# A change to a kernel

A Trainium2 kernel in Tile. Each change is traced through the code before it is run; then its result is given, and at the end why.

## The inputs

From the reference program:

~~~python
D_MODEL = 1024
BATCH = 1
SEQ = 512
DEPTH = 1
GRID_W = 64
D_MIX = D_MODEL
EPS = 1e-6
CONV_W = 256
CONV_K = 3
NA_HEADS = 4
NA_DH = 64
NA_W = NA_HEADS * NA_DH
NA_KH = 8
NA_KW = 16
GDN_HEADS = 4
GDN_DK = 128
GDN_DV = 128
GDN_W = GDN_HEADS * GDN_DV
GDN_CONV_K = 3
GDN_CHUNK = 64
GDN_QKV = 2 * GDN_HEADS * GDN_DK + GDN_W
IN_SPLITS = (CONV_W, CONV_W, CONV_W, NA_W, NA_W, NA_W, GDN_QKV, GDN_W, 2 * GDN_HEADS, 2 * GDN_HEADS)
D_IN = 3 * CONV_W + 3 * NA_W + GDN_QKV + GDN_W + 4 * GDN_HEADS
N_GROUPS = 4
EXPERTS_PER_GROUP = 8
N_EXPERTS = N_GROUPS * EXPERTS_PER_GROUP
TOP_K = 2
D_EXPERT = 512
MOE_BLOCK = 256
CHUNK = 64
HEAD_DIM = 64
N_HEADS_FOX = 8
N_HEADS_CHUNK = 8
WIDTH_FOX = N_HEADS_FOX * HEAD_DIM
WIDTH_CHUNK = N_HEADS_CHUNK * HEAD_DIM
LEFT_CHUNKS = 8
BAND_CHUNKS = LEFT_CHUNKS + 1
REL_CLIP = 128
Q_BLOCK = 128
D_FF = 2816
CONV_WIDTH = 3
LN_EPS = 1e-5
N_MOD = 6
PROJ_COLS = sum(PROJ_SIZES)
_drawn_inputs = setup_inputs
def setup_inputs(seed=0):
    out = dict(first_inputs(seed))
    for name, value in second_inputs(seed + 1).items():
        if name != "x":
            out[name + "_2"] = value
    return out
def setup_inputs(seed=0):
    import zlib
    import numpy as np
    out = dict(_drawn_inputs(seed))
    spreads = {}
    factors = {'norm_mix_w': 4.857,
     'norm_ffn_w': 15.078,
     'na_rpb': 50.373,
     'gdn_a_log': 2.99,
     'gdn_norm_w': 41.841,
     'router_group_b': 64.0,
     'router_expert_b': 64.0,
     'rel_bias_2': 5.837,
     'conv_b_2': 8.0,
     'b_ada_2': 6.537,
     'ln1_b_2': 5.416,
     'ln2_b_2': 5.681}
    for name, (base, spread) in spreads.items():
        noise = np.random.default_rng([zlib.crc32(name.encode()), seed]).standard_normal(out[name].shape)
        drawn = base * np.exp(spread * noise) if base else spread * noise
        out[name] = __import__('jax').numpy.asarray(drawn.astype(out[name].dtype))
    for name, factor in factors.items():
        out[name] = (out[name] * factor).astype(out[name].dtype)
    return out
~~~

## The kernel

This version passes the check below. Parts that the changes do not touch are left out, as marked.

~~~python
import math
from contextlib import ExitStack, contextmanager
import concourse.bass as bass
import concourse.tile as tile
from concourse import bass_utils, mybir
from concourse._compat import with_exitstack
F32 = mybir.dt.float32
F32R = mybir.dt.float32r
BF16 = mybir.dt.bfloat16
I32 = mybir.dt.int32
AF = mybir.ActivationFunctionType
OP = mybir.AluOpType
AX = mybir.AxisListType
P = 128
T = 512
D = 1024
KT = D // P
NTT = T // P
NEG = -1.0e30
CAP = 64
NE = 32
NS, NS2, NS3 = 3, 5, 2
XLAG = 2
NPRE = 4
NOV = 2
NSG = NE - NPRE - NOV
NB = NSG + 2 * NOV
# ... lines 28 to 34 stand in the diff
          3: [(1, 0, 1, 0), (1, 1, 1, 1), (1, 1, 1, 1)],
          1: [(1, 1, 0, 4)]}
SEQ1 = ("S0 B0 S1 M0 B1 R0 S2 M1 C0 s s B2 R1 S3 M2 C1 s s B3 R2 " + "a " * 9 + "M3 C2 R3 C3 s s s s " + "A b " * 9 + "B d " * 9 +
        "w " + "D " * 9)
W2A = (8, 9, 10)
SHARE = 3
WB = 4
LEAD = 12.0
LA = 4
AE = (0, 0, 1, 1)
QB, PTB, NCB = 12, 4, 4
NR = T // CAP - 1
# ... lines 47 to 56 left out
def order_tiles(spec):
    c, out = {}, []
    for ch in spec:
        i = c[ch] = c.get(ch, -1) + 1
        out.append(("g", "kqv".index(ch), i) if ch in "kqv" else ("c", i // 3, i % 3) if ch == "c" else (ch, i, 0))
# ... lines 62 to 65 left out
for _name, _w in (("c", 8), ("c2", 8), ("nmix", 8), ("nffn", 8), ("bada", 48), ("bada2", 48), ("conva", 6),
# ... lines 67 to 79 left out
class Plan:
    def __init__(self):
        self.st, self.now, self.at = [], 0.0, {}
    def add(self, prio, gen, after=0.0):
        self.st.append([prio, len(self.st), self.now + after, gen, ()])
        self.st.sort(key=lambda s: s[:2])
    def done(self, name, after=0.0):
        self.at[name] = self.now + after
    def run(self):
        while self.st:
            best, soon = None, 1e9
            for s in self.st:
                if any(n not in self.at for n in s[4]):
                    continue
                r = max([s[2]] + [self.at[n] for n in s[4]])
# ... lines 95 to 98 left out
            if best is None:
# ... lines 100 to 102 left out
            c = next(best[3], None)
            if c is None:
                self.st.remove(best)
            elif isinstance(c[0], str):
# ... lines 107 to 110 left out
def run_all(*gens):
    for g in gens:
        for _ in g:
            pass
@with_exitstack
def kernel_body(ctx: ExitStack, tc: tile.TileContext, a: dict, out, dbg=None, stop=99):
    nc = tc.nc
    PSUM = bass.MemoryType.PSUM
    def open_pool(name, stack=None, **kw):
        s = ExitStack() if stack is None else stack
# ... lines 121 to 127 left out
    def nm(s):
        uid[0] += 1
        return f"{s}_{uid[0]}"
    def bank():
        return ps.tile([P, 512], F32, tag="b", name=nm("b"))
    def wtile(src, pool=None, tag="ws"):
        kw = {"xs": {"bufs": 2}, "kg": {"bufs": 1}, "we": {"bufs": NE4}}.get(tag, {})
        t = (pool or stream).tile([P, 2048], F32, tag=tag, name=nm(tag), **kw)
        n = 1
        for x in src.shape[1:]:
            n *= x
        v = t[:, :n]
        if len(src.shape) == 4:
            v = v.rearrange("p (a b c) -> p a b c", a=src.shape[1], b=src.shape[2])
        elif len(src.shape) == 3:
            v = v.rearrange("p (a b) -> p a b", a=src.shape[1])
        nc.sync.dma_start(v, src)
        return v
    def mm(o, l, r, start, stop):
        nc.tensor.matmul(o, l, r, start=start, stop=stop)
    def stt(o, i0, s, i1, op0, op1, **kw):
        return nc.vector.scalar_tensor_tensor(o, i0, s, i1, op0=op0, op1=op1, **kw)
    def tt(o, i0, i1, op, eng=None):
        (eng or nc.vector).tensor_tensor(o, i0, i1, op)
    def ts_(o, i0, s1, s2, op0, op1=None, eng=None):
        if op1 is None:
            (eng or nc.vector).tensor_scalar(o, i0, s1, None, op0=op0)
        else:
            (eng or nc.vector).tensor_scalar(o, i0, s1, s2, op0=op0, op1=op1)
    def f32v(x):
        return x.bitcast(F32)
    ENG = (mybir.EngineType.PE, mybir.EngineType.DVE, mybir.EngineType.Activation)
    def order(i, before):
        tc.add_manual_dep(i, before.name, mybir.DependencyInfo(mybir.DependencyClass.NoSync, mybir.DependencyReason.DATA),
                          reason="order of issue")
    @contextmanager
    def in_order(chain=True, ENG=ENG):
        traced = nc.cur_bb.bb.instructions
        last = traced[-1]
        yield
        n = next(k for k in reversed(range(len(traced))) if traced[k] is last) + 1
        prev = {}
        for i in reversed(traced[:n]):
            if i.engine in ENG and i.engine not in prev:
                prev[i.engine] = i
                if len(prev) == len(ENG):
                    break
        for i in traced[n:]:
            if i.engine in ENG:
                if i.engine in prev:
                    order(i, prev[i.engine])
                if chain:
                    prev[i.engine] = i
    def dump(name, ap):
        if dbg is not None:
            dbg(name, ap)
    NT8 = range(KT)
# ... lines 185 to 193 left out
    def col(n, i=None, w=1):
        s, e = _COLS[n]
        return cols[:, s:e] if i is None else cols[:, s + i:s + i + w]
# ... lines 197 to 204 left out
    def row_dram(colv, n, pool, scale=1.0):
        tp = bank()
        nc.tensor.transpose(tp[0:n, 0:colv.shape[0]], colv, ident)
# ... lines 208 to 212 left out
    class QSum:
        def __init__(self, n):
            self.o, self.i, self.n = bank(), 0, n
# ... lines 216 to 230 left out
    class RunSum:
        def __init__(self, pool, n):
            self.acc = pool.tile([P, T], F32, name=nm("acc"))
            self.prev, self.i, self.n = None, 0, n
        def add(self, t):
            self.i += 1
            if self.i == self.n:
                self.last = t
            elif self.i == 2:
                tt(self.acc, self.prev, t, OP.add, nc.gpsimd)
            elif self.i > 2:
                tt(self.acc, self.acc, t, OP.add, nc.gpsimd)
            self.prev = t
        def cols(self):
            return tok_cols([self.acc, self.last])
    def square(pool, t):
        s_ = pool.tile([P, T], F32, tag="sq", name=nm("sq"), bufs=3)
        nc.scalar.activation(s_, t, AF.Square)
        return s_
    def rsqrt(o, i, scale, eps):
        ts_(o, i, scale, eps, OP.mult, OP.add)
        nc.scalar.activation(o, o, AF.Sqrt)
        nc.vector.reciprocal(o, o)
    def rsqrt_n(o, i, scale, eps):
        x = small.tile(list(o.shape), F32, tag="nrx", name=nm("nrx"))
        t = small.tile(list(o.shape), F32, tag="nrt", name=nm("nrt"))
        ts_(x, i, scale, eps, OP.mult, OP.add)
        ts_(o.bitcast(I32), x.bitcast(I32), -0.5, float(0x5f3759df), OP.mult, OP.add)
        for _ in range(3):
# ... lines 260 to 262 left out
    def split(hi, lo, src, leng=None):
        nc.scalar.copy(hi, src)
        tt(lo, src, f32v(hi), OP.subtract, leng)
    class Act:
        def __init__(self, pool, n, tag, bufs):
            self.hi, self.lo = [], []
            for _ in range(n):
                self.hi.append(pool.tile([P, T], F32R, tag=tag, name=nm(tag), bufs=bufs))
                self.lo.append(pool.tile([P, T], F32R, tag=tag, name=nm(tag), bufs=bufs))
    def wsplit(pool, src, shape, bufs, leng=None):
        wh = pool.tile([P] + list(shape), F32R, tag="wh", name=nm("wh"), bufs=bufs)
        wl = pool.tile([P] + list(shape), F32R, tag="wl", name=nm("wl"), bufs=bufs)
        split(wh, wl, src, leng)
# ... lines 276 to 290 left out
    def proj_N(o, act, wh, wl, k, n):
        for j in range(NTT):
            s = slice(j * P, (j + 1) * P)
# ... lines 294 to 296 left out
    def log1p_exp_neg_abs(o, y, pool, tag):
        sh = list(y.shape)
# ... lines 299 to 301 left out
        ts_(t2, t1, 2.0, None, OP.add)
# ... lines 303 to 305 left out
        ts_(t3, t2, 1.0 / 17, 1.0 / 15, OP.mult, OP.add)
        for n in (13, 11, 9, 7, 5, 3, 1):
            tt(t3, t3, t2, OP.mult)
            ts_(t3, t3, 1.0 / n, None, OP.add)
# ... lines 310 to 312 left out
    def c2(name, shape=(P, T), dt=F32):
        return CN.tile(list(shape), dt, tag="t2", name=nm(name), bufs=8)
    def c4(name, shape, dt=F32R):
        return c4p[1].tile(list(shape), dt, tag="w4", name=nm(name), bufs=2 * NW)
    def csplit(src, shape, leng=None):
        wh, wl = c4("wh", shape), c4("wl", shape)
        split(wh, wl, src, leng)
# ... lines 320 to 334 left out
    def ada(pool, wname, mod, b, w=None):
        w = wtile(a[wname][b]) if w is None else w
# ... lines 337 to 358 left out
    class Heap:
        @staticmethod
        def tile(shape, dt, tag=None, name=None, bufs=None):
            return ht(tag or name, dt)
# ... lines 363 to 373 left out
    def begin_front():
# ... lines 375 to 380 left out
        def ada_dma(b):
            ada_w[b] = wtile(a["wada"][b])
# ... lines 383 to 394 left out
        def slab_split(i):
            for m in range(2):
                w0[m, i] = [ht("w0", F32R).rearrange("p (k f) -> p k f", k=4) for _ in range(2)]
# ... lines 398 to 408 left out
        for k in NT8:
# ... lines 410 to 437 left out
        for j in NT8:
# ... lines 439 to 473 left out
            ada_next.append((wn_, md, b, wtile(a[wn_][b]) if wn_ != "c2" else None))
# ... lines 475 to 477 left out
        for _ in range(n):
# ... lines 479 to 494 left out
    def nat_out():
# ... lines 496 to 504 left out
        for jp in range(2):
            nv = ht("nv").rearrange("p (j f) -> p j f", j=2)
            for i in range(2):
                src = nvd[:, 16 * (2 * jp + i):16 * (2 * jp + i) + 16, :].rearrange("r c f -> c r f")
# ... lines 509 to 535 left out
        nc.scalar.activation(o, src, AF.Copy, scale=taps[1])
# ... lines 537 to 597 left out
    def na_units():
# ... lines 599 to 601 left out
        def finish(x):
# ... lines 603 to 611 left out
            for t in range(t0, t1 + 1):
                d_, s_ = PT[t][:, (i - first[t]) * P:(i - first[t] + 1) * P], tp[:, (t - t0) * P:(t - t0 + 1) * P]
# ... lines 614 to 635 left out
        for h in range(4):
# ... lines 637 to 639 left out
            PT = [ht("PT") for _ in range(4)]
            for i in range(4):
# ... lines 642 to 652 left out
                pend.append((h, i, t0, t1, sp, den, PT))
# ... lines 654 to 665 left out
    hs = [{} for _ in range(4)]
# ... lines 667 to 679 left out
    def prep(h):
        C = hs[h]
# ... lines 682 to 692 left out
        gm = [ht4("gm") for _ in range(2)]
# ... lines 694 to 696 left out
        for d, r in ((0, "LE"), (1, "LT")):
# ... lines 698 to 702 left out
            dd.append(dec)
# ... lines 704 to 707 left out
        dd.append(ht4("dec"))
# ... lines 709 to 721 left out
        for r in range(15, 0, -1):
# ... lines 723 to 725 left out
            tt(X[:, 0:r, r:16], X[:, 0:r, r:16], v, OP.subtract, nc.gpsimd)
# ... lines 727 to 729 left out
        for j, x in enumerate((X, XT)):
            i_ = nc.sync.dma_start(blocks16(xd[h % 2][j]), x)
            order(i_.ins, st["dma"])
# ... lines 733 to 743 left out
    def levels(h):
        C = hs[h]
        for n in ("L16", "L32", "L64"):
            bt = []
            for d in range(2):
# ... lines 749 to 753 left out
                bt.append(BT)
                yield 0.94, L_A * d
            for d in range(2):
# ... lines 757 to 761 left out
                tt(x, x, o.rearrange("p (c j) -> p c j", c=4), OP.subtract)
# ... lines 763 to 771 left out
        C["Y"] = [C["X"][0], C["XT"][1]]
        del C["G"], C["X"], C["XT"]
        plan.done("L%d" % h)
    def scan(h):
        C = hs[h]
        Y = C["Y"]
# ... lines 778 to 781 left out
        for step in range(4):
            W = []
            for d in range(2):
# ... lines 785 to 796 left out
                W.append((d, c, q_, rhs))
            yield 0.46, L_S
            V = []
            for d, c, q_, rhs in W:
                mm(q_[1], Y[d][:, c], rhs, True, True)
# ... lines 802 to 806 left out
                V.append(vw)
            yield 0.46, L_S
            for (d, c, q_, _), vw in zip(W, V):
                Sn = None
                if step < 3:
                    kd = F1.tile([P, P], F32, tag="kd", name=nm("kd"), bufs=2)
                    ts_(kd, kn[h][:, c], ekd[:, d, c, h:h + 1], 0.0, OP.mult, OP.add, nc.gpsimd)
# ... lines 814 to 842 left out
    def norm(h):
# ... lines 844 to 849 left out
        yg[h] = c2("yg")
        stt(yg[h], tp, col("gnorm"), zs[h], OP.mult, OP.mult)
        yield 0.94, 0.0
    def chain(*gs):
        for g_ in gs:
            yield from g_
# ... lines 856 to 864 left out
    def kqv(kind, h, o):
# ... lines 866 to 869 left out
        if nat is not None:
# ... lines 871 to 873 left out
    def dense():
        nat_out()
        for m, (t, x, y) in enumerate(TILES):
# ... lines 877 to 898 left out
            if m == len(TILES) - 2:
                st["wo"] = wtile(a["w_outT"][0])
# ... lines 901 to 904 left out
            elif t == "c":
                post_conv(x, y, o)
            elif t == "z":
# ... lines 908 to 910 left out
            elif t == "g":
# ... lines 912 to 916 left out
    def na_all():
        yield from need("m%d" % ORD.rindex("n"))
        yield 0.0, 2.0
        for _ in na_units():
            yield 1.5, L_NA
    with in_order(False, (mybir.EngineType.SP,)):
# ... lines 923 to 926 left out
        plan.run()
# ... lines 928 to 933 left out
    moe = ExitStack()
    stream2 = moe.enter_context(tc.tile_pool(name="stream2", bufs=NS2, reuse_waits="tile"))
    moe, M = open_pool("moe", moe)
# ... lines 937 to 940 left out
    class C2:
        @staticmethod
        def tile(shape, dt, tag=None, name=None, bufs=None):
            return c2(tag or name, shape, dt)
    K = M.tile([P, 2, NTT], F32, name="K")
    ud = dpool.tile([T, D], F32, name="ud")
    yd = dpool.tile([2 * T, D], F32, name="yd")
    rt = M.tile([P, NTT, 2, 9], BF16, name="rt")
    tokr = M.tile([P, T], F32, name="tokr")
    nc.sync.dma_start(tokr, a["tokr"].broadcast_to([P, T]))
    nc.scalar.copy(rt[:, :, :, 0:3], col("rt").rearrange("p (j i n) -> p j i n", j=NTT, i=2))
    olist = M.tile([P, P], F32, name="olist")
    oint = M.tile([P, 2, P], I32, name="oint")
    G2 = M.tile([P, D], F32, name="G2")
    pat = M.tile([P, 256], F32, name="pat")
    nc.sync.dma_start(pat, a["pat"].broadcast_to([P, 256]))
# ... lines 957 to 961 left out
    codes = M0.tile([P, NR + 2, NE], F32, name="codes")
    nc.sync.dma_start(codes.rearrange("p r e -> p (r e)"), a["codes"].broadcast_to([P, (NR + 2) * NE]))
    xt = [M.tile([P, 4, T], F32, tag="xs", name=nm("xt"), bufs=2) for _ in range(2)]
    for k in range(0, KT, 2):
        nc.sync.dma_start(xt[k // 4][:, k % 4:k % 4 + 2], a["xT"][:, k:k + 2])
    xt = [xt[k // 4][:, k % 4] for k in NT8]
# ... lines 968 to 975 left out
    def x1_turn(m):
# ... lines 977 to 979 left out
        for jp in range(2):
            src = tp[:, jp * 256:jp * 256 + 256].rearrange("p (j f) -> p j f", j=2)
            d_ = xb[:, 2 * jp:2 * jp + 2, m * P:(m + 1) * P]
            if jp or m >= KT - XLAG:
                nc.scalar.copy(d_, src)
            else:
                nc.vector.tensor_copy(d_, src)
    def rows_out(m0_, m1_):
        nc.sync.dma_start(ud.rearrange("(j p) f -> p j f", p=P)[:, :, m0_ * P:m1_ * P], xb[:, :, m0_ * P:m1_ * P])
    for m in range(KT + XLAG):
        if m < KT:
            if m % 2 == 0:
                w = st["wo"] if m == 0 else wtile(a["w_outT"][m // 2])
# ... lines 993 to 996 left out
        if m == 0:
            with in_order(False):
# ... lines 999 to 1002 left out
                for k in NT8:
# ... lines 1004 to 1026 left out
    def parts(n, x):
        r_ = small.tile([P, NTT, 2], F32, tag="prt", name=nm("prt"))
        for i in range(3):
            nc.gpsimd.tensor_copy(rt[:, :, :, n + i], r_ if i else x)
            if i < 2:
                tt(r_, r_ if i else x, rt[:, :, :, n + i], OP.subtract, nc.gpsimd)
    pls = c2("pls")
# ... lines 1034 to 1043 left out
    parts(3, rs[:, :, None].to_broadcast([P, NTT, 2]))
    dump("lg", lg)
    def s3(n, w=1, pool=M0):
        return pool.tile([P, NTT, w], F32, name=nm(n))
    def bcl(x, w):
        return x.to_broadcast([P, NTT, w])
    def first_max(vals, w, mx, oh):
        nc.vector.tensor_reduce(mx[:, :, 0], vals, axis=AX.X, op=OP.max)
        t = s3("fm", w)
        idx = s3("ix")
        io = row("iota")[:, None, :w].to_broadcast([P, NTT, w])
        tt(t, vals, bcl(mx, w), OP.is_lt)
        stt(t, t, 1000.0, io, OP.mult, OP.add)
# ... lines 1057 to 1063 stand in the diff
    ts_(pen, og, 1.0, -NEG, OP.subtract, OP.mult)
    tt(el.rearrange("p j (q e) -> p (j q) e", q=4), lg[:, :, 4:36].rearrange("p j (q e) -> p j q e", q=4),
       pen.rearrange("p j q -> p (j q)")[:, :, None].to_broadcast([P, NTT * 4, 8]), OP.add)
    m1, m2 = s3("m1"), s3("m2")
    A1, A2 = s3("A1", 32), s3("A2", 32)
    first_max(el, 32, m1, A1)
    stt(el, A1, 3.0 * NEG, el, OP.mult, OP.add)
    first_max(el, 32, m2, A2)
    Ab = M0.tile([P, NTT, 32], BF16, name="Ab")
    tt(Ab, A1, A2, OP.add)
    ltb = M0.tile([P, P], BF16, name="ltb")
# ... lines 1075 to 1084 left out
    key = s3("key", 32)
    tt(key, pr_[:, :128].rearrange("p (j e) -> p j e", j=NTT),
       row("e512")[:, None, :].to_broadcast([P, NTT, 32]), OP.add)
    for i, A in enumerate((A1, A2)):
        t = s3("kt", 32)
        tt(t, key, A, OP.mult)
        nc.vector.tensor_reduce(K[:, i, :], t, axis=AX.X, op=OP.add)
    def group(p0):
        sl = c2("slots", (P, 256))
        tt(sl.rearrange("p (b s) -> p b s", b=4), olist[:, p0:p0 + 4][:, :, None].to_broadcast([P, 4, CAP]),
           pat[:, None, 0:CAP].to_broadcast([P, 4, CAP]), OP.add)
        return make_xs(sl, 1 if p0 == NSG + 2 else 2)
    ya.close()
    c4p[0].close()
    ex_, EX = open_pool("ex", side="right")
    xg = [EX.tile([P, D], F32, name="xg%d" % h) for h in range(2)]
# ... lines 1101 to 1118 stand in the diff
                ts_(oh_[i][:, j, :w], slots[:, :w], K[:, i, j:j + 1], None, OP.is_equal)
        yield
        b = bank()[:, :2 * n].rearrange("p (h n) -> p h n", h=2)
        for h in range(nh):
            for j in range(NTT):
                for i in range(2):
                    mm(b[:, h], oh_[i][:, j, h * P:(h + 1) * P], rt[:, j, i, :n], j == 0 and i == 0, j == NTT - 1 and i == 1)
        sc = small.tile([P, 3, 2], F32, tag="sc", name=nm("sc"))
# ... lines 1127 to 1133 stand in the diff
        for h in range(nh):
            nc.gpsimd.indirect_dma_start(out=xg[h][:np_], out_offset=None, in_=ud[:, :],
                                         in_offset=bass.IndirectOffsetOnAxis(ap=gi[:np_, h:h + 1], axis=0),
                                         bounds_check=T - 1, oob_is_err=False)
        nc.vector.tensor_reduce(sc[:, 1, :nh], b[:, :nh, 3:6], axis=AX.X, op=OP.add)
        for h in range(nh):
            ts_(dg[:, h], ident, sc[:, 1, h:h + 1], None, OP.mult)
        tt(e[:, :nh], e[:, :nh], b[:, :nh, 2], OP.add)
        last[0] = stt(ri[:, :nh], sc[:, 0, :nh], -1.0, e[:, :nh], OP.add, OP.add)
        if n > 6:
# ... lines 1144 to 1156 stand in the diff
    seq, nis = list(WSEQ), [0]
    ahead, st3 = [], [None]
    def issue(src, skip=""):
        nis[0] += 1
        skip += "e" if nis[0] > 6 * NE - NLATE else ""
        i = next(i for i, c in enumerate(seq) if c not in skip)
        c = seq.pop(i)
        if c != "x":
            seq.append(c)
        pool, tag = {"s": (stream, "ws"), "t": (stream2, "ws2"), "u": (st3[0], "ws3"), "x": (M, "xs"), "k": (M, "kg"),
                     "e": (EX, "we")}[c]
        return wtile(src, pool, tag)
    def wexp(src):
        return ahead.pop(0) if ahead else issue(src)
# ... lines 1171 to 1174 left out
        return [w[0][q], w[1][q]] if q < 2 else list(w[2])
    def order_w(us_):
        for i, u in enumerate(us_):
            for q in range(2):
                yield from wreq(u, q)
            if i:
                yield from wreq(us_[i - 1], 2)
        yield from wreq(us_[-1], 2)
    def static(e):
        return lambda: [[a[n][e, q] for q in range(2)] for n in ("ew1", "ew3", "ew2")]
# ... lines 1185 to 1210 stand in the diff
        b = [bank(), bank()]
        for kh in range(2):
            w1, w3 = [wexp(x) for x in wreq(u, kh)]
            for i in range(4):
                k = 4 * kh + i
                mm(b[0][r[0], :], xs[:, k, sl], w1[:, i, :], k == 0, k == KT - 1)
                mm(b[1][r[1], :], xs[:, k, sl], w3[:, i, :], k == 0, k == KT - 1)
            if kh == 0:
                yield
        s_, g_ = c2("sil", (n, 512)), c2("ge", (n, 512))
        nc.scalar.activation(s_, b[0][r[0], :], AF.Silu)
        tt(g_, s_, b[1][r[1], :], OP.mult)
        yield
        tp = bank()
        for k in range(4):
            nc.tensor.transpose(tp[:, k * n:(k + 1) * n], g_[:, k * P:(k + 1) * P], ident[0:n, 0:n])
        gT = c2("gT", (P, 4 * n)).rearrange("p (k s) -> p k s", k=4)
        nc.scalar.copy(gT.rearrange("p k s -> p (k s)"), tp[:, :4 * n])
        yield
        b = [bank(), bank()]
        w2s = wreq(u, 2)
        for kh in range(2):
            w2 = wexp(w2s[kh])
            for i in range(2):
                k = 2 * kh + i
                for q in range(2):
                    mm(b[q][r[q], :], gT[:, k, :], w2[:, i, q * 512:(q + 1) * 512], k == 0, k == 3)
        yield [b[q][r[q], :] for q in range(2)]
    def slot_side(sc):
        S = c2("S", dt=F32R)
        ts_(S, tokr, sc[:, 0:1], None, OP.is_equal)
        return S, sc[:, 2:3]
    def out_tile():
        return EX.tile([P, D], F32, tag="y", name=nm("y"), bufs=3)
    def evac(b, Y, r):
        for q in range(2):
            f_ = slice(q * 512, (q + 1) * 512)
            tt(Y[r, f_], b[q], G2[r, f_], OP.mult)
    def evac_y(b, Yh, Yl, gsl, r, leng):
        for q in range(2):
            y, f_ = c2("y")[r], slice(q * 512, (q + 1) * 512)
            stt(y, b[q], gsl[r], G2[r, f_], OP.mult, OP.mult)
            split(Yh[r, f_], Yl[r, f_], y, leng)
    def scatter(Yh, Yl, S, js=range(NTT)):
        for j in js:
            for q in range(2):
                f_ = slice(q * 512, (q + 1) * 512)
# ... lines 1258 to 1262 left out
    def dyn(i):
        ev = nc.values_load(oint[0:1, 0, i:i + 1] if isinstance(i, int) else oint[0:1, 0, bass.ds(i, 1)], min_val=0,
                            max_val=NE - 1, engines=(mybir.EngineType.SP,))
# ... lines 1266 to 1268 left out
    def results(u, b):
        ps_, r = u["pair"], u["rows"]
        if u["last"]:
            if "Y" not in ps_:
                ps_["S"], ps_["Y"] = slot_side(made[ps_["grp"]][2]["sc"][:, :, ps_["h"]]), \
                    [EX.tile([P, D], F32R, tag="y", name=nm("Yp"), bufs=3) for _ in range(2)]
            evac_y(b, *ps_["Y"], ps_["S"][1], r, nc.gpsimd if u["last"] < ONEHOT else None)
            if r.stop == P:
                late.append((*ps_["Y"], ps_["S"][0]))
            return
        if "Y" not in ps_:
            ps_["Y"] = out_tile()
        evac(b, ps_["Y"], r)
        if r.stop == P:
            send(ps_["Y"], made[ps_["grp"]][2]["ri"], ps_["h"])
    def run(us_):
        prev = None
        def end(p):
            next(p[1])
            nc.scalar.activation(small.tile([P, 1], F32, tag="warm", name=nm("warm")), ones[:, 0:1], AF.Sqrt)
            results(p[0], next(p[1]))
        for u in us_:
            h = u.get("hook", lambda i: None)
            h(0)
            x = expert(u["xs"](), u["sl"], u)
            next(x)
            h(1)
            if prev:
                next(prev[1])
            h(2)
            next(x)
            h(3)
            if prev:
                results(prev[0], next(prev[1]))
# ... lines 1303 to 1306 left out
    def listing():
        with tc.issue_after(last[0].ins):
            cntf = M0.tile([P, NE], F32, name="cntf")
            nc.vector.tensor_copy(cntf, pr_[:, 128:160])
            ones_r = M0.tile([P, NR * NE], F32, name="ones_r")
            nc.vector.memset(ones_r, 1.0)
            where = M0.tile([P, NR + 2, NE], F32, name="where")
            fl = M0.tile([P, NR, NE], F32, name="fl")
            for r in range(NR):
                ts_(fl[:, r, :], cntf, float(CAP * (r + 1)), None, OP.is_gt)
            two, one, nt, no = [M0.tile([P, NE], F32, name="l%d" % i) for i in range(4)]
            nc.vector.tensor_copy(two, fl[:, 0, :])
            nc.vector.memset(two[:, :NPRE], 0.0)
            nc.vector.tensor_tensor_scan(nt, ones_r[:, :NE], two, 0.0, OP.mult, OP.add)
            stt(two, nt, NOV + 0.5, two, OP.is_lt, OP.mult)
            ts_(one, two, -1.0, 1.0, OP.mult, OP.add)
            nc.vector.memset(one[:, :NPRE], 0.0)
            nc.vector.tensor_tensor_scan(no, ones_r[:, :NE], one, 0.0, OP.mult, OP.add)
            ts_(nt, nt, -2.0, float(NSG + 2 * NOV + 1), OP.mult, OP.add)
            tt(nt, nt, two, OP.mult)
            ex1 = M0.tile([P, NE], F32, name="ex1")
            ts_(ex1, no, -float(NSG + 1), 0.0, OP.add, OP.max)
            tt(no, no, ex1, OP.add)
            tt(no, no, one, OP.mult)
            tt(where[:, 0, :], no, nt, OP.add)
            ts_(ex1, where[:, 0, :], float(NSG), None, OP.is_gt)
            stt(where[:, 1, :], where[:, 0, :], 1.0, ex1, OP.add, OP.mult)
            tt(fl[:, 0, :], fl[:, 0, :], two, OP.subtract)
            flf = fl.rearrange("p r e -> p (r e)")
            run = M0.tile([P, NR * NE], F32, name="run")
            nc.vector.tensor_tensor_scan(run, ones_r, flf, 0.0, OP.mult, OP.add)
            stt(where[:, 2:, :].rearrange("p r e -> p (r e)"), run, float(NB), flf, OP.add, OP.mult)
# ... lines 1339 to 1356 stand in the diff
            with tc.For_i(NB, nov, 1) as it:
# ... lines 1358 to 1372 stand in the diff
        g_ = []
        for p in range(p0, min(p0 + 4, NB)):
            if p < NSG:
                g_.append({"w": lambda p=p: dyn(p), "n": CAP})
            elif (p - NSG) % 2 == 0:
                g_.append({"w": lambda p=p: dyn(p), "n": P})
# ... lines 1379 to 1385 stand in the diff
                if k not in made:
                    made[k] = group(seq_g[k - 1])
                for _ in range(PLAN_F[len(groups[g_]) if g_ else 0][i][q]):
                    next(made[k][1], None)
        return steps
    for n, g_ in enumerate(groups):
        at = 0
        pairs = [{"grp": n, "h": h} for h in range(2)]
        for i, u in enumerate(g_):
            u["xs"] = lambda n=n: made[n][0]
            u["sl"] = slice(at, at + u["n"])
            u["rows"] = slice(at % P, at % P + u["n"])
            u["pair"] = pairs[at // P]
            u["hook"] = hook(n, i)
            at += u["n"]
    flat_us = [u for g_ in groups for u in g_]
    for i, u in enumerate(flat_us):
        u["last"] = max(0, (i - (len(flat_us) - 2 * ONEHOT)) // 2 + 1)
    def zero_rows():
        z = out_tile()
        nc.gpsimd.memset(z, 0.0)
        for u in flat_us[-2 * ONEHOT::2]:
            send(z, made[u["pair"]["grp"]][2]["ri"], u["pair"]["h"])
    def come_back():
        ts = []
        for j in range(NTT):
            t = EX.tile([P, 2048], F32, tag="we", name=nm("yb"), bufs=NE4).rearrange("p (i f) -> p i f", i=2)
            nc.gpsimd.dma_start(t, yd.rearrange("(i j p) f -> j p i f", i=2, j=NTT)[j])
            ts.append(t)
        yield
        for j in range(NTT):
            for i in range(2):
                stt(xb[:, j], ts[j][:, i], gt[:, i, j:j + 1], xb[:, j], OP.mult, OP.add)
            yield
    back = come_back()
    def last_hook(i, h):
        def steps(q):
            h(q)
            if i == 2 and q > 2 or i == 3 and q < 3:
                next(back)
            if i % 2:
                if not q:
                    st["S"] = scatter(*late.pop())
                next(st["S"])
        return steps
    for i in range(4):
        flat_us[i - 4]["hook"] = last_hook(i, flat_us[i - 4]["hook"])
# ... lines 1433 to 1442 stand in the diff
    def drow(pool, n):
        t = pool.tile([P, D], F32, name=nm(n))
        nc.sync.dma_start(t, a[n].broadcast_to([P, D]))
        return t
    def mrow(pool, c, n):
        t = pool.tile([P, D], F32, name=nm(n))
        for i in range(2):
            nc.scalar.copy(t[:, i * 512:(i + 1) * 512], bc_rows(c[:, 4 * i:4 * i + 4]))
        return t
    def sc1(n, bufs=4):
# ... lines 1453 to 1456 left out
    def turned(act, us, A, B, pool, j0=0, share=9):
        n = len(us) * P
        w_ = slice(j0 * P, j0 * P + n)
        for k in NT8:
# ... lines 1461 to 1465 left out
            ts_(t, tp, A[:, k:k + 1], B[:, k:k + 1], OP.mult, OP.add)
            tt(act.lo[k][:, w_], t, f32v(act.hi[k][:, w_]), OP.subtract, None if k % share == share - 1 else nc.gpsimd)
            yield
    ts_(mods2[:, 8:16], mods2[:, 8:16], 1.0, None, OP.add)
    ALPHA = 2.0 ** 0.25
    if stop <= 4:
        run_all(scatter(*late.pop()))
# ... lines 1473 to 1489 left out
    def moments(j):
        nmu, v, ir2 = sc1("nmu"), sc1("var"), sc1("ir2")
        ts_(nmu, sums[j], 0.0, -1.0 / D, OP.add, OP.mult)
        sqsum(C2, v, us[j], nmu)
        q_ = rx[:, j:j + 1]
        ts_(q_, q_, 1.0 / D, 1e-6, OP.mult, OP.add)
        ts_(ir2, q_, 1e-5, None, OP.mult)
        sums[j] = nmu, v, ir2
    def root(j):
        nmu, v, ir2 = sums[j]
        ts_(v, v, 1.0 / D, ir2, OP.mult, OP.add)
        nc.scalar.activation(v, v, AF.Sqrt)
    def scaled(j):
        nmu, v, _ = sums[j]
        nc.vector.reciprocal(v, v)
        if j % 2:
            ts_(us[j], us[j], nmu, v, OP.add, OP.mult)
# ... lines 1507 to 1509 left out
    NG = 8
    wcnt, w2ahead = [0], {}
    def w2_split(i):
        if i % 2 == 0:
            st["w2"] = wtile(a["w_in2T"][i // 2])
# ... lines 1515 to 1520 left out
    v1p = [[bank() for _ in range(2)] for _ in range(2)]
    def v1_split(hf, w, leng):
        for kp in range(4):
# ... lines 1524 to 1526 left out
            v1w.append((wh, wl))
            yield
    def v1_mm(js):
        for hf in range(2):
            for k in NT8:
                wh, wl = [x[:, k % 2] for x in v1w[4 * hf + k // 2]]
                for j in js:
                    t = slice(j * P, (j + 1) * P)
# ... lines 1535 to 1540 left out
    with in_order():
        wv = [wtile(a["w_v2"][1, hf]) for hf in range(2)]
        s_ = chain(v1_split(0, wv[0], nc.gpsimd), v1_split(1, wv[1], None))
# ... lines 1544 to 1552 left out
        def get(c):
            if c not in tr_:
                if c in "ABD":
                    tr_[c] = v1_mm({"A": [0], "B": [1], "D": [2, 3]}[c])
                else:
                    j0, j1 = {"a": (0, 1), "b": (1, 2), "d": (2, 4)}[c]
                    tr_[c] = turned(hB, us[j0:j1], mods2[:, 8:16], mods2[:, 0:8], BX, j0)
            return tr_[c]
        for c in SEQ1.split():
            if len(c) == 2:
                {"S": lambda t: run_all(scatter(*last2, [t])), "B": begin, "M": moments, "R": root, "C": scaled}[c[0]](int(c[1]))
            elif c == "s":
                next(s_, None)
            elif c == "w":
                for i in W2A:
                    w2ahead[i] = w2_split(i)
            else:
                next(get(c), None)
        assert all(next(g_, 0) == 0 for g_ in tr_.values())
# ... lines 1572 to 1579 left out
    gates = [None] * 16
# ... lines 1581 to 1584 left out
    ts_(dmask, cmg[:, 1], 1.0, -NEG, OP.subtract, OP.mult)
    qkv = {br: {"q": [None] * 4, "k": [None] * 4} for br in range(2)}
    def proj_v(br):
        vN = qkv[br]["v"] = [B2.tile([P, 512], F32, tag="gate", name=nm("vN"), bufs=NG) if br else
                             BA.tile([P, 512], F32, name=nm("vN")) for _ in range(NTT)]
# ... lines 1590 to 1594 left out
        for hf in range(2):
            wv = wtile(a["w_v2"][br, hf])
            pv = [bank(), bank()]
            o = [pv[j // 2][:, (j % 2) * 256:(j % 2) * 256 + 256] for j in range(NTT)]
            for kp in range(2):
                wh, wl = wsplit(B2, wv[:, 4 * kp:4 * kp + 4, :], (4, 256), WB, nc.gpsimd if kp else None)
                for i in range(4):
                    k = 4 * kp + i
                    for j in range(NTT):
                        t = slice(j * P, (j + 1) * P)
# ... lines 1605 to 1610 left out
    def proj_qk(br, j):
        def t(n):
            return BA.tile([P, T], F32R, tag="qk", name=nm(n), bufs=QB)
        r = [slice(0, 64), slice(64, P)]
        o = tile_T(8 * br + 2 * j)
        qkv[br]["q"][j] = q = [t("q") for _ in range(2)]
        for i in range(2):
            nc.scalar.activation(q[i][r[i]], o[r[i]], AF.Copy, scale=0.125)
            stt(q[i][r[1 - i]], o[r[i]], 0.125, f32v(q[i][r[i]]), OP.mult, OP.subtract)
        yield 5.2
        o = tile_T(8 * br + 2 * j + 1)
        kh, kl = [t("kh") for _ in range(2)], [t("kl") for _ in range(2)]
        qkv[br]["k"][j] = kh, kl
        for i in range(2):
            nc.scalar.copy(kh[i][r[i]], o[r[i]])
            nc.scalar.copy(kh[i][r[1 - i]], o[r[i]])
            for h_ in r:
                tt(kl[i][h_], o[r[i]], f32v(kh[i][r[i]]), OP.subtract)
        yield 5.2
    def gate_tile(n, pool):
        o = tile_T(16 + n)
        gates[n] = pool.tile([P, T], F32, tag="gate", name=nm("gate"), bufs=NG if pool is B2 else 16 - NG)
        nc.scalar.activation(gates[n], o, AF.Tanh, scale=0.5)
        yield 5.2
    def forget_gates():
# ... lines 1636 to 1641 left out
        for k in NT8:
# ... lines 1643 to 1655 left out
        stt(lf, fy, 0.0, lf, OP.min, OP.subtract)
# ... lines 1657 to 1668 left out
    def attention():
        pend = []
        def finish(x):
# ... lines 1672 to 1676 left out
            else:
                ts_(sp[:, :w_], sp[:, :w_], den, None, OP.mult, eng=nc.gpsimd)
# ... lines 1679 to 1687 left out
            if i == 3 and hh == 1:
                v = qkv[br]["v"]
                for k in range(4):
                    for g_ in range(2):
                        h = 2 * hp + g_
                        nc.tensor.matmul(po[64 * g_:64 * g_ + 64, k * P:], v[k][:, 64 * h:64 * h + 64],
                                         PT[g_][:, PO[k]:PO[k] + T - k * P], start=k == 0, stop=k == 3,
                                         skip_group_check=True)
                nc.scalar.copy(oF[:, 4 * br + hp, :], po)
        for br in (1, 0):
            q = qkv[br]
            for hp in range(4):
                nb, PT = [], []
                for hh in range(2):
# ... lines 1702 to 1708 left out
                    nb.append(n_)
                    PT.append(BA.tile([P, 1280], F32, tag="PT", name=nm("PT"), bufs=PTB))
                po = None
                for i in range(NTT):
                    for hh in range(2):
# ... lines 1714 to 1731 left out
                        pend.append((br, hp, hh, i, sp, den, PT, po))
# ... lines 1733 to 1741 left out
    def weave(main, n, side, cost, lead):
        done = 0.0
        for i, _ in enumerate(main):
            while done < lead + (cost - lead) * (i + 1) / n:
                c_ = next(side, None)
                if c_ is None:
# ... lines 1748 to 1751 left out
        run_all(side)
    qk11 = proj_qk(1, 1)
    with in_order():
        run_all(proj_v(1), proj_qk(1, 0))
        next(qk11)
# ... lines 1757 to 1762 left out
    ts_(mods2[:, 32:48], mods2[:, 32:48], 1.0, None, OP.add)
    ts_(mods2[:, 16:24], mods2[:, 16:24], 1.0, 0.5, OP.add, OP.mult)
# ... lines 1765 to 1772 left out
    run_all(*[gate_tile(n, BC) for n in range(NG, 16)])
    mg = Act(B2, KT, "hB", 16)
    for m in NT8:
        if m % 4 == 0:
            w = [wtile(a["w_br"][br, m // 4]) for br in range(2)]
        for br in range(2):
# ... lines 1779 to 1785 left out
            stt(gates[n], gates[n], 1.0, o, OP.add, OP.mult)
        tt(gates[2 * m], gates[2 * m], gates[2 * m + 1], OP.add, nc.gpsimd)
        split(mg.hi[m], mg.lo[m], gates[2 * m])
# ... lines 1789 to 1794 left out
    for j in range(NTT):
        ts_(xb[:, j], xb[:, j], rx[:, j:j + 1], ALPHA, OP.mult, OP.mult)
        tt(xb[:, j], xb[:, j], arow, OP.mult, nc.gpsimd if j % 2 else None)
    def mm_tok(o, act, k, j, wh, wl, first, last_):
        s_ = slice(j * P, (j + 1) * P)
        mm(o, act.hi[k][:, s_], wh, first, False)
        mm(o, act.lo[k][:, s_], wh, False, False)
        mm(o, act.hi[k][:, s_], wl, False, last_)
    def gated(pool, o, row_, y, accum=None, scale=1.0):
        t = pool.tile([P, 512], F32, tag="gt", name=nm("gt"), bufs=2)
        tt(t, o, row_, OP.mult)
        if accum is None:
# ... lines 1807 to 1809 left out
    halves = [slice(0, 512), slice(512, D)]
    def row_scaled(w, row_):
        tt(w, w, row_[:, None].to_broadcast(list(w.shape)), OP.mult, nc.gpsimd)
    s1 = W2.tile([P, NTT, 2], F32, name="s1")
    us, st1, st2 = [None] * NTT, [None] * NTT, [None] * NTT
    def spread(pool, y, s_):
        nmu, v = sc1("nmu"), sc1("var")
        ts_(nmu, s_[0], s_[1] if len(s_) > 1 else 0.0, -1.0 / D, OP.add, OP.mult)
        sqsum(pool, v, y, nmu)
        return nmu, v
    def root_(v):
        ts_(v, v, 1.0 / D, 1e-5, OP.mult, OP.add)
# ... lines 1822 to 1845 left out
    def up_first(f, val, wu):
        w = []
        for i in range(2):
            wh, wl = [B2.tile([P, 4, P], F32R, tag="gate", name=nm("up"), bufs=NG) for _ in range(2)]
            split(wh, wl, wu[:, val, 4 * i:4 * i + 4], nc.gpsimd if val else None)
            w.append((wh, wl))
# ... lines 1852 to 1855 left out
    def up_half(w, o, pair):
        s_ = slice(256 * pair, 256 * pair + 256)
# ... lines 1858 to 1993 left out
def layout(i):
# ... lines 1995 to 2066 left out
    gates = np.stack([t[6], t[7]], axis=1).reshape(16, P, KT, P)
# ... lines 2068 to 2102 left out
~~~

## The check

Each version is built for the chip and then run in the instruction-level simulator with its race detector on. The run must end, and the outputs must be finite and agree with the reference within bounds. A version can fail by a data race, a semaphore race, a deadlock, NaN or inf, wrong values, a read of memory that it has not written, or a refusal by the build. The simulator fills memory that was never written with NaN and refuses most reads of bytes that still belong to an earlier tile. Tile gives a tile its slot at its first write; tiles of one tag take their slots in the order in which the code first writes them, while other ready work may be reordered; a deadlock over slots is found when the kernel is built.

## Change 1, to the kernel above

~~~diff
--- before.py
+++ after.py
@@ -28,7 +28,7 @@
 seq_g = [0, 4, NSG - 2, 8, NSG + 2, 12, 16, 20]
 NE4 = 4
 NLATE = 38
-WSEQ = "tttttkssseeee"
+WSEQ = "tttttkssseeeex"
 ONEHOT = 3
 PLAN_F = {0: [(0, 0, 0, 0), (0, 0, 0, 0), (1, 0, 1, 0), (2, 2, 2, 2)],
           4: [(1, 0, 1, 0), (0, 0, 0, 0), (1, 1, 1, 1), (1, 1, 1, 1)],
@@ -1057,7 +1057,7 @@
         nc.vector.tensor_reduce(idx[:, :, 0], t, axis=AX.X, op=OP.min)
         tt(oh, io, bcl(idx, w), OP.is_equal)
     gl = lg[:, :, 0:4]
-    gmx, og, eg4, pg = s3("gmx"), s3("og", 4), s3("eg4", 4), s3("pg")
+    gmx, og = s3("gmx"), s3("og", 4)
     first_max(gl, 4, gmx, og)
     el = s3("el", 32)
     pen = s3("pen", 4)
@@ -1101,18 +1101,18 @@
     for h in range(2):
         nc.gpsimd.memset(xg[h], 0.0)
     oh_ = [EX.tile([P, NTT, 256], BF16, name="oh%d" % i) for i in range(2)]
-    def evac_x(o, b, m):
+    def evac_x(o, b, eng, m):
         A, B = ab[:, 8 + m:9 + m], mods[:, 24 + m:25 + m]
-        if m % 2:
+        if eng % 2:
             nc.scalar.activation(o, b, AF.Identity, scale=A, bias=B)
         else:
             ts_(o, b, A, B, OP.mult, OP.add)
-    def make_xs(slots, nh=2, n=9, np_=P):
+    def make_xs(slots, nh=2, n=9, apart=False):
         xs = M.tile([P, KT, 256], F32, tag="xs", name=nm("xs"), bufs=2)
         ix = {}
-        return xs, fill_xs(slots, xs, nh, n, np_, ix), ix
+        return xs, fill_xs(slots, [xs[:, m] for m in NT8], nh, n, P, ix, apart), ix
     last = [None]
-    def fill_xs(slots, xs, nh, n, np_, ix):
+    def fill_xs(slots, xs, nh, n, np_, ix, apart=False, dg=None):
         w = nh * P
         for j in range(NTT):
             for i in range(2):
@@ -1127,7 +1127,8 @@
         e = small.tile([P, 2], F32, tag="se", name=nm("se"), bufs=2)
         gi = small.tile([P, 2], I32, tag="gi", name=nm("gi"), bufs=2)
         ri = M.tile([P, 2], I32, tag="ri", name=nm("ri"), bufs=3)
-        dg = M.tile([P, 2, P], F32, tag="dg", name=nm("dg"), bufs=1)
+        if dg is None:
+            dg = M.tile([P, 2, P], F32, tag="dg", name=nm("dg"), bufs=1)
         nc.vector.tensor_reduce(sc[:, 0, :nh], b[:, :nh, 0:2], axis=AX.X, op=OP.add)
         ts_(e[:, :nh], sc[:, 0, :nh], 0.0, 4096.0, OP.is_equal, OP.mult)
         stt(gi[:, :nh], sc[:, 0, :nh], -1.0, e[:, :nh], OP.add, OP.add)
@@ -1144,13 +1145,14 @@
             nc.vector.tensor_reduce(sc[:, 2, :nh], b[:, :nh, 6:9], axis=AX.X, op=OP.add)
         ix["ri"], ix["sc"] = ri, sc
         yield
-        for m in NT8:
-            b = bank()[:, :256]
-            w = (nh - 1) * P + np_
-            for h in range(nh):
-                mm(b[:, h * P:h * P + np_], xg[h][:np_, m * P:(m + 1) * P], dg[:np_, h, :np_], True, True)
-            evac_x(xs[:, m, :w], b[:, :w], m)
-            yield
+        for hs_ in ([[h] for h in range(nh)] if apart else [range(nh)]):
+            for m in NT8:
+                b = bank()[:, :256]
+                w = slice(hs_[0] * P, hs_[-1] * P + np_)
+                for h in hs_:
+                    mm(b[:, h * P:h * P + np_], xg[h][:np_, m * P:(m + 1) * P], dg[:np_, h, :np_], True, True)
+                evac_x(xs[m][:, w], b[:, w], 1 if apart and not hs_[0] else m, m)
+                yield
     def send(Y, ri, h, np_=P):
         nc.gpsimd.indirect_dma_start(out=yd[:, :], out_offset=bass.IndirectOffsetOnAxis(ap=ri[:np_, h:h + 1], axis=0),
                                      in_=Y[:np_], in_offset=None, bounds_check=2 * T - 1, oob_is_err=False)
@@ -1185,26 +1187,23 @@
     wq = order_w([{"w": static(e)} for e in range(NPRE)])
     for _ in WSEQ:
         ahead.append(issue(next(wq)))
-    xl = M.tile([P, KT, 256], F32, tag="xs", name="xl", bufs=2)
-    made = {0: make_xs(pat, n=6)}
+    made = {0: make_xs(pat, n=6, apart=True)}
     next(made[0][1])
     next(made[0][1])
-    with tc.issue_after(last[0].ins):
-        tt(eg4, gl, bcl(gmx, 4), OP.subtract)
+    eg4, pg, ex, dn = s3("eg4", 4, M), s3("pg", 1, M), s3("ex", 1, M), s3("dn", 1, M)
+    gt = M.tile([P, 2, NTT], F32, name="gt")
+    def gates():
         nc.scalar.activation(eg4, eg4, AF.Exp)
         nc.vector.tensor_reduce(pg[:, :, 0], eg4, axis=AX.X, op=OP.add)
         nc.vector.reciprocal(pg, pg)
-        gt = M.tile([P, 2, NTT], F32, name="gt")
-        ex = s3("ex")
-        tt(ex, m2, m1, OP.subtract)
         nc.scalar.activation(ex, ex, AF.Exp)
-        dn = s3("dn")
         ts_(dn, ex, 1.0, None, OP.add)
         nc.vector.reciprocal(dn, dn)
         tt(gt[:, 0, :], pg[:, :, 0], dn[:, :, 0], OP.mult)
         tt(gt[:, 1, :], gt[:, 0, :], ex[:, :, 0], OP.mult)
         dump("K", K)
         dump("gt", gt)
+        parts(6, gt.rearrange("p i j -> p j i"))
     def expert(xs, sl, u, wexp=wexp):
         n = sl.stop - sl.start
         r = [slice(0, n), slice(P - n, P)]
@@ -1339,18 +1338,41 @@
             entc = M0.tile([P, 1], F32, name="entc")
             wf_ = where.rearrange("p r e -> p (r e)")
             stt(wf_, wf_, col("pos1"), codes.rearrange("p r e -> p (r e)"), OP.is_equal, OP.mult, accum_out=entc)
+            tt(eg4, gl, bcl(gmx, 4), OP.subtract)
+            tt(ex, m2, m1, OP.subtract)
+            ts_(oint[:, 1, 0:1], run[:, NR * NE - 1:NR * NE], float(NB), None, OP.add)
+        with in_order():
+            for _ in NT8:
+                next(made[0][1])
             nc.vector.tensor_copy(olist, bc_rows(entc, 1)[:, :P])
             oef = M0.tile([P, P], F32, name="oef")
             ts_(oef, olist, 1.0 / 512, -0.5 + 1.0 / 1024, OP.mult, OP.add)
             nc.vector.tensor_copy(oint[:, 0, :], oef)
-            ts_(oint[:, 1, 0:1], run[:, NR * NE - 1:NR * NE], float(NB), None, OP.add)
             dump("olist", olist)
             dump("oint", oint[:, 0, :])
     def rows_():
         listing()
         m0.close()
         st3[0] = moe.enter_context(tc.tile_pool(name="stream3", bufs=NS3, reuse_waits="tile"))
-        parts(6, gt.rearrange("p i j -> p j i"))
+        seq[:0] = "u" * NS3
+        for _ in range(NS3):
+            ahead.append(issue(next(wq)))
+    class Parts:
+        def __init__(self, get):
+            self.get, self.at = get, (None, None)
+        def __getitem__(self, i):
+            return self.get(self, *i)
+    def loop_w(src):
+        n = 1024 // src.shape[2]
+        def get(s_, _, i, f):
+            if s_.at[0] != i // n:
+                t = out_tile()
+                nc.sync.dma_start(t.rearrange("p (i f) -> p i f", i=n), src[:, i // n * n:i // n * n + n])
+                s_.at = i // n, t
+            f = f.indices(src.shape[2])
+            o = i % n * src.shape[2]
+            return s_.at[1][:, o + f[0]:o + f[1]]
+        return Parts(get)
     def beyond():
         if a.get("_over", True):
             nov = nc.values_load(oint[0:1, 1, 0:1], min_val=NB, max_val=NB + 2 * T // CAP - 1)
@@ -1358,15 +1380,18 @@
                 u = {"w": dyn(it)}
                 kb = small.tile([P, 1], F32, tag="gsl", name=nm("kb"))
                 nc.vector.tensor_copy(kb, olist[:, bass.ds(it, 1)])
-                sl = c2("sl", (P, 256))
+                sl = c2("sl")
+                dg, sl = sl[:, 256:384][:, None, :], sl[:, :256]
                 ts_(sl, pat, kb, None, OP.add)
                 ix = {}
-                run_all(fill_xs(sl, xl, 1, 9, CAP, ix))
-                x = expert(xl, slice(0, CAP), u, lambda src: wtile(src, st3[0], "ws3"))
+                xl = [c2("xl").rearrange("p (m s) -> p m s", m=2) for _ in range(KT // 2)]
+                run_all(fill_xs(sl, [xl[m // 2][:, m % 2] for m in NT8], 1, 6, CAP, ix, dg=dg))
+                x = expert(Parts(lambda s_, _, k, r: xl[k // 2][:, k % 2, r]), slice(0, CAP), u, loop_w)
                 for _ in range(3):
                     next(x)
+                b = next(x)
                 Y = out_tile()
-                evac(next(x), Y, slice(0, CAP))
+                evac(b, Y, slice(0, CAP))
                 send(Y, ix["ri"], 0, CAP)
     groups = [[{"w": static(e), "n": CAP} for e in range(NPRE)]]
     for p0 in seq_g:
@@ -1379,7 +1404,10 @@
         groups.append(g_)
     def hook(g_, i):
         def steps(q):
-            if i == 0 and q == 1:
+            if g_ == 0 and i == 0:
+                for _ in range(2):
+                    next(made[0][1])
+            elif i == 0 and q == 1:
                 run_all(made[g_][1])
             k = g_ + 1
             if k < len(groups):
@@ -1433,10 +1461,8 @@
     flat_us[-8]["after"] = zero_rows
     flat_us[-7]["after"] = lambda: next(back)
     rows_()
-    run_all(made[0][1])
     beyond()
-    seq[:0] = "x" + "u" * NS3
-    M.tile([P, KT, 256], F32, tag="xs", name="xl2", bufs=2)
+    gates()
     with in_order():
         run(flat_us)
     run_all(back)
~~~

### Trace

1. Hunks in order.
 - `WSEQ` gains a final "x", the M tag "xs".
 - `eg4`/`pg` leave the first `s3` line.
 - `evac_x` takes `eng`; `make_xs`/`fill_xs` take `apart`, an optional `dg` and a list of `xs` pieces; the fill loop can run per half.
 - `xl` goes; `made[0]` is `apart`; the gate arithmetic becomes `gates()`, with its tiles in M.
 - `listing` gets two subtracts, an earlier `oint[:, 1]` write and an `in_order` block with 8 fill steps.
 - `rows_` issues two "u" weights; `Parts`/`loop_w` put loop weights in "y" slots.
 - `beyond` takes `sl`, `dg` and `xl` from tag "t2" and uses n=6.
 - The group 0 hook does the second half; the end calls `gates()`.

2. Steps of `made[0]`. With nh=2, `apart` yields 1 + 1 + 2×8 = 18 times. Two `next` calls follow `made`, eight run in `listing`, and `for _ in range(2)` at q = 0..3 of unit 0 gives eight: 18, so no StopIteration. Trip h=0: `w = slice(0, 128)`, mm writes `b[:, 0:128]`, evac reads those columns. Trip h=1: `slice(128, 256)`, mm writes `b[:, 128:256]`, evac reads the same. No unwritten PSUM column is read. Half 0 has eng 1 (ScalarE); half 1 alternates. With `apart` false, `hs_` is `range(nh)`; nh=1, np_=64 gives slice(0,64).

3. Does any expert read a half too early? Units 0 and 1 have `sl` 0:64 and 64:128, half 0, filled in `listing`. Unit 2 reads 128:192; half 1 ends at `h(3)` of unit 0. Written first.

4. What of half 1 survives `beyond()`? It reads `xg[1]`, and `dg[:, 1]` of the M tile with bufs=1. In the loop nh=1, so the gather writes `xg[0][:64]` only, and `if dg is None` keeps the loop off the M tile. `xg[0]` was consumed in `listing`. `oh_` was consumed by the first two steps. `ri` has bufs=3: one held by `made[0]`, the others serve the loop.

5. Slots of "xs" (2). `xt` held both earlier. The first `issue` round now ends in "x" and takes one; `made[0]`'s xs takes the other at its first evac. The next is `made[1]`'s xs. Could that wait for ever on the "x" weight? Weight order is u0 four, u1 four, u0's w2 two, u2 four: index 13, the "x" weight, is the second q=1 tile of unit 2, read at its second `next(x)` before `h(3)`. `PLAN_F[0]` gives `made[1]` zero steps in units 0 and 1, two in unit 2 (the one-hot and the gather), and evacs only from `h(0)` of unit 3. The read comes first on every chained engine.

6. Weight sequence. After 14 issues `seq` is back to its 13 characters, since "x" is not appended. `seq[:0] = "u" * NS3` then gives weights 14 and 15, which `order_w` makes u1's w2. `run` consumes u0 q0, q1; u1 q0, q1; u0 w2; u2 q0, q1; u1 w2. That agrees with 16 entries of `ahead`. wq holds 24, so `next(wq)` does not run out. `stream3` is opened before "u" is used. The loop no longer uses "ws3", whose two slots are now held by `ahead`.

7. `loop_w` by hand. w1 has four blocks of 512 (`w1[:, i, :]`, 2048 columns in `wtile`): n = 2. i=0 makes a [P,1024] tile from blocks 0:2; i=1 returns columns 512:1024; i=2 makes another. w2: n = 1, one tile per i, and q selects 0:512 or 512:1024 through `f.indices`. Slots of "y" are three: w1-t0, w3-t0, w1-t1, then w3-t1 needs w1-t0's slot, last read by the i=1 matmul, already traced before. No cycle. For w2, four tiles follow singly; `Y = out_tile()` now comes after `b = next(x)`, so no early-claimed Y stands in the way.

8. "t2" in the loop: `sl`, four `xl`, `sil`, `ge`, `gT` are 8 with bufs=8. If other tiles were still held, these 8 could not all have a slot. Each `xl` is 2×256 = 512 columns. `dg` is columns 256:384 as [P,1,128]; `ts_(dg[:, h], ...)` writes it at h=0 before `dg[:64, 0, :64]` is read. `Parts` receives (slice, k, sl) and returns `xl[k // 2][:, k % 2, 0:64]`, the columns that `evac_x` wrote.

9. `rt` columns 6:9 are now written in `gates()`, after `beyond`. Who reads them before? `made[0]` and the loop have n=6 and slice `:n`; `sc[:, 2]` is skipped. Groups with n=9 are built from hooks, after `gates()`. Closed.

10. Gate inputs. `eg4` and `ex` are written in `listing` from `gl`, `gmx`, `m2`, `m1` ahead of `m0.close()`, and live in M until `gates()` takes their Exp; `pg` and `dn` are written before they are read. The line that allocates `lg` is left out, but no printed line closes a pool between the old read and this one. The later `gates = [None] * 16` rebinds only after the call. `listing` assigns `ex1`, not `ex`, so the closure holds.

11. The `in_order` block in `listing` chains PE, DVE and ScalarE in traced order. Each fill bank is evacuated right after its matmul, and the gather behind `xg` was traced before. `entc` is written by the preceding DVE work, which precedes `bc_rows`. No instruction waits on a later one. In unit 0's hooks two expert banks are live beside one fill bank at a time. Matmul and evac sharing a bank are ordered by Tile's tracking of each tile.

12. SP queue: the "u" DMAs wait for M0's bytes, which DVE work in `listing` releases; the `values_load` comes behind and needs `oint`, also from `listing`. The "x" DMA waits for `xt`'s readers, traced earlier. Neither waits on something queued after it.

13. Space: M grows by four small tiles, at most about 160 bytes a partition; "y", "t2" and "xs" keep their sizes. The total cannot be formed here.

14. Weighing: no fault was found. The riskiest access is half 1 of `made[0]` surviving `beyond()`, closed by `if dg is None` with nh=1 touching only `xg[0]`; next is the "x" weight against `made[1]`, closed by `PLAN_F[0]`. The remaining risk is unseen lines and space. The version is expected to run clean and agree with the reference.

Verdict before the run: it passes the check (chance of passing: 83 in 100).

### Result

The version passed the check. It also gave the right result on a Trainium2 chip.

## Why change 1 passed

A near version deadlocked:

~~~text
DeadlockException: Deadlock detected!
Tile ws2_1044_4503 (needed by I-4504, InstDMACopy from kernel.py::144) is waiting for a slot of tag 'ws2' of pool 'stream2' (bufs=5); all of that tag's slots are held by ws2_925_3972, ws2_926_3974, ws2_927_3976, ws2_928_3978, ws2_929_3980.
Tile kg_1061_4570 (needed by I-4571, InstDMACopy from kernel.py::144) is waiting for a slot of tag 'kg' of pool 'moe' (bufs=1); all of that tag's slots are held by kg_930_3982.
Tile dg_972_4195 (needed by I-4144, BassTileLoopBlock from kernel.py::1378) is waiting for a slot of tag 'dg' of pool 'moe' (bufs=1); all of that tag's slots are held by dg_945_4030.
[cut]
~~~

From that version to this one:

~~~diff
--- before.py
+++ after.py
@@ -1113,5 +1113,5 @@
         return xs, fill_xs(slots, [xs[:, m] for m in NT8], nh, n, P, ix, apart), ix
     last = [None]
-    def fill_xs(slots, xs, nh, n, np_, ix, apart=False):
+    def fill_xs(slots, xs, nh, n, np_, ix, apart=False, dg=None):
         w = nh * P
         for j in range(NTT):
@@ -1128,5 +1128,6 @@
         gi = small.tile([P, 2], I32, tag="gi", name=nm("gi"), bufs=2)
         ri = M.tile([P, 2], I32, tag="ri", name=nm("ri"), bufs=3)
-        dg = M.tile([P, 2, P], F32, tag="dg", name=nm("dg"), bufs=1)
+        if dg is None:
+            dg = M.tile([P, 2, P], F32, tag="dg", name=nm("dg"), bufs=1)
         nc.vector.tensor_reduce(sc[:, 0, :nh], b[:, :nh, 0:2], axis=AX.X, op=OP.add)
         ts_(e[:, :nh], sc[:, 0, :nh], 0.0, 4096.0, OP.is_equal, OP.mult)
@@ -1380,9 +1381,10 @@
                 kb = small.tile([P, 1], F32, tag="gsl", name=nm("kb"))
                 nc.vector.tensor_copy(kb, olist[:, bass.ds(it, 1)])
-                sl = c2("sl", (P, 256))
+                sl = c2("sl")
+                dg, sl = sl[:, 256:384][:, None, :], sl[:, :256]
                 ts_(sl, pat, kb, None, OP.add)
                 ix = {}
                 xl = [c2("xl").rearrange("p (m s) -> p m s", m=2) for _ in range(KT // 2)]
-                run_all(fill_xs(sl, [xl[m // 2][:, m % 2] for m in NT8], 1, 6, CAP, ix))
+                run_all(fill_xs(sl, [xl[m // 2][:, m % 2] for m in NT8], 1, 6, CAP, ix, dg=dg))
                 x = expert(Parts(lambda s_, _, k, r: xl[k // 2][:, k % 2, r]), slice(0, CAP), u, loop_w)
                 for _ in range(3):
~~~

The delicate place is the `dg` tile of `made[0]`. It comes from pool M with `bufs=1`, and the second half of `made[0]`'s fill matmuls reads `dg[:, 1]` in unit 0's hooks, which are traced after `beyond()`. In the version before the change, `run_all(made[0][1])` stood before `beyond()`, so the last reads of that tile came before the loop's request for the tag.

The near version already split the fill, but its loop body still took a tile of tag `dg`. Its message names the pair: `dg_972_4195`, needed by `I-4144, BassTileLoopBlock`, waits for the one slot, held by `dg_945_4030`. The holder's remaining readers come after the loop in the code, and they write banks of tag "b", of which the loop first writes its own before them, so the slot cannot be freed first. The `ws2` and `kg` waits in the message are likely consequences: experts that would free those weights also run after the loop.

This version hands the loop columns 256:384 of its own `sl` tile, `dg, sl = sl[:, 256:384][:, None, :], sl[:, :256]`, and `if dg is None` leaves M's slot alone. `nh=1` fits the [P, 1, 128] view. The deciding rule, that a tile keeps its slot until its last access (here a read), comes from the message together with `bufs=1`. The pass on the chip is reported in the result.

The trace in hindsight. Step 4 decided it: half 1 needs "`dg[:, 1]` of the M tile with bufs=1", and `if dg is None` keeps the loop off it. It asks whether the data would "survive"; the near version shows that the consequence is a wait for the slot at build, not an overwrite.

One reason is false: step 7 credits the later `Y = out_tile()` call with keeping Y from an early claim, but a tile takes its slot at its first write, and in the old line `evac(next(x), Y, slice(0, CAP))` that write already came after `next(x)`. The conclusion there stands. Recounted: 18 yields, index 13 for "x", 16 entries in `ahead`, 24 in `wq`, eight "t2" tiles in the loop, and 160 bytes if the three 16-byte tiles are padded to 32.

Step 10 (`lg`) and step 13 (space) rested on left-out lines, step 8's "If other tiles were still held" and step 12's release of M0 on assumption. The pass settles that the build fits and finds no slot cycle.

To carry over. When a change defers part of a tile's readers past a loop, check every tag of which that loop body requests a tile: with `bufs=1` and the holder's last read bound to follow the loop (as here through a tag whose tiles the loop writes first), the build finds a deadlock; other ready work may be reordered ahead of it.
